# A change to a kernel

A Trainium2 kernel in Tile. Each change is traced through the code before it is run; then its result is given, and at the end why.

## The inputs

From the reference program:

~~~python
D_MODEL = 2048
BATCH = 1
SEQ = 256
DEPTH = 2
CHUNK = 64
Q_BLOCK = 128
D_MIX = D_MODEL
D_ATT = D_MIX // 2
D_SSM = D_MIX - D_ATT
N_HEADS = 8
HEAD_DV = D_ATT // N_HEADS
HEAD_DK = HEAD_DV // 2
SSM_GROUP = 16
N_GROUPS = D_SSM // SSM_GROUP
STATE = 64
N_BUCKETS = 32
MAX_DISTANCE = 128
EPS = 1e-6
NEG_INF = -1e30
D_IN = 4 * D_ATT + 2 * D_SSM
kernel_name = "hybrid_diffattn_s5_parallel_heads"
_drawn_inputs = setup_inputs
def setup_inputs(seed: int = 0) -> dict:
    key = jax.random.key(seed)
    ks = jax.random.split(key, 20)
    f32 = jnp.float32
    nrm = lambda k, shape, s: jax.random.normal(k, shape, f32) * s
    x = jax.random.normal(ks[0], (BATCH, SEQ, D_MODEL), f32)
    rel_bias = nrm(ks[1], (N_BUCKETS, N_HEADS), 0.1)
    pre_norm_g = 1.0 + nrm(ks[2], (DEPTH, D_MODEL), 0.02)
    post_norm_g = 1.0 + nrm(ks[3], (DEPTH, D_MODEL), 0.02)
    w_in = nrm(ks[4], (DEPTH, D_MODEL, D_IN), D_MODEL ** -0.5)
    lambda_q1 = nrm(ks[5], (DEPTH, HEAD_DK), 0.1)
    lambda_k1 = nrm(ks[6], (DEPTH, HEAD_DK), 0.1)
    lambda_q2 = nrm(ks[7], (DEPTH, HEAD_DK), 0.1)
    lambda_k2 = nrm(ks[8], (DEPTH, HEAD_DK), 0.1)
    subln_g = 1.0 + nrm(ks[9], (DEPTH, HEAD_DV), 0.02)
    ssm_a_re = -0.5 + nrm(ks[10], (DEPTH, N_GROUPS, STATE), 0.01)
    ssm_a_im = (math.pi * jnp.arange(STATE, dtype=f32))[None, None, :] + nrm(ks[11], (DEPTH, N_GROUPS, STATE), 0.01)
    ssm_log_dt = jax.random.uniform(ks[12], (DEPTH, N_GROUPS), f32, math.log(1e-3), math.log(1e-1))
    ssm_b_re = nrm(ks[13], (DEPTH, N_GROUPS, STATE, SSM_GROUP), (2 * SSM_GROUP) ** -0.5)
    ssm_b_im = nrm(ks[14], (DEPTH, N_GROUPS, STATE, SSM_GROUP), (2 * SSM_GROUP) ** -0.5)
    ssm_c_re = nrm(ks[15], (DEPTH, N_GROUPS, SSM_GROUP, STATE), (2 * STATE) ** -0.5)
    ssm_c_im = nrm(ks[16], (DEPTH, N_GROUPS, SSM_GROUP, STATE), (2 * STATE) ** -0.5)
    ssm_d = nrm(ks[17], (DEPTH, D_SSM), 1.0)
    w_glu = nrm(ks[18], (DEPTH, D_SSM, 2 * D_SSM), D_SSM ** -0.5)
    w_out = nrm(ks[19], (DEPTH, D_MIX, D_MODEL), D_MIX ** -0.5)
    return {"x": x, "rel_bias": rel_bias, "pre_norm_g": pre_norm_g, "post_norm_g": post_norm_g,
            "w_in": w_in, "lambda_q1": lambda_q1, "lambda_k1": lambda_k1,
            "lambda_q2": lambda_q2, "lambda_k2": lambda_k2, "subln_g": subln_g,
            "ssm_a_re": ssm_a_re, "ssm_a_im": ssm_a_im, "ssm_log_dt": ssm_log_dt,
            "ssm_b_re": ssm_b_re, "ssm_b_im": ssm_b_im, "ssm_c_re": ssm_c_re,
            "ssm_c_im": ssm_c_im, "ssm_d": ssm_d, "w_glu": w_glu, "w_out": w_out}
def setup_inputs(seed=0):
    import zlib
    import numpy as np
    out = dict(_drawn_inputs(seed))
    spreads = {}
    factors = {'subln_g': 2.802,
     'ssm_a_re': 8.0,
     'ssm_b_re': 3.039,
     'ssm_b_im': 3.097,
     'ssm_c_re': 3.063,
     'ssm_c_im': 3.01}
    for name, (base, spread) in spreads.items():
        noise = np.random.default_rng([zlib.crc32(name.encode()), seed]).standard_normal(out[name].shape)
        drawn = base * np.exp(spread * noise) if base else spread * noise
        out[name] = __import__('jax').numpy.asarray(drawn.astype(out[name].dtype))
    for name, factor in factors.items():
        out[name] = (out[name] * factor).astype(out[name].dtype)
    return out
~~~

## The kernel

This version passes the check below. Parts that the changes do not touch are left out, as marked.

~~~python
import math
from collections import deque
from contextlib import ExitStack
import concourse.bass as bass
import concourse.tile as tile
from concourse import mybir
from concourse._compat import with_exitstack
from concourse.masks import make_identity
F32 = mybir.dt.float32
F32R = mybir.dt.float32r
I32 = mybir.dt.int32
AF = mybir.ActivationFunctionType
ALU = mybir.AluOpType
AX = mybir.AxisListType
DEPTH = 2
D = 2048
HEADS = 8
NPAIR = 32
EPS = 1e-6
NK = 3.0 / 16.0
DK = math.sqrt(D)
NEG = -1e30
MAGIC = 12582912.0
SC = 70
# ... lines 25 to 27 left out
TB = 38
PG = 1
CAP = 1500.0
RES = 0.0
SA = 51
SD = 2
SB = (75, 65)
SE = (2, 2)
PB = (80, 79)
PD = (1, 1)
F0 = 7
EB = 400
W3 = 4
WB = 1
LT = 6
LB = 2
SX = 144
NA = 2
TPS = ([(0, 1024), (1024, 1024)], [(0, 512), (512, 768), (1280, 768)])
WY = 2
UB = 1500
YS = (3, 3)
GELU_C = math.sqrt(2.0 / math.pi)
BUCKET_STARTS = [0, 1, 2, 3, 4, 5, 6, 7, 8, 12, 16, 23, 32, 46, 64, 91]
COL = {"q": 0, "k": 1024, "v": 2048, "za": 3072, "u": 4096, "zs": 5120}
@with_exitstack
def hybrid_trunk(ctx: ExitStack, tc, x, rel_bias, pre_norm_g, post_norm_g, w_in, lambda_q1, lambda_k1,
# ... lines 55 to 57 left out
    V, A, P, G, SY = nc.vector, nc.scalar, nc.tensor, nc.gpsimd, nc.sync
    cp = ctx.enter_context(tc.tile_pool(name="cp", bufs=1))
    rp = ctx.enter_context(tc.tile_pool(name="rp", bufs=1))
    wp = ctx.enter_context(tc.tile_pool(name="wp", bufs=5))
    sp = ctx.enter_context(tc.tile_pool(name="sp", bufs=3))
    tp = ctx.enter_context(tc.tile_pool(name="tp", bufs=3))
    t5 = ctx.enter_context(tc.tile_pool(name="t5", bufs=2))
    ty = ctx.enter_context(tc.tile_pool(name="ty", bufs=1))
    scp = ctx.enter_context(tc.tile_pool(name="sc", bufs=1))
    st = ctx.enter_context(tc.tile_pool(name="st", bufs=2))
    pa = ctx.enter_context(tc.tile_pool(name="pa", bufs=4, space=bass.MemoryType.PSUM))
    pb = ctx.enter_context(tc.tile_pool(name="pb", bufs=4, space=bass.MemoryType.PSUM))
    dp = ctx.enter_context(tc.tile_pool(name="dp", bufs=1, space=bass.MemoryType.DRAM))
    def R(i, name, dt=F32):
        return rp.tile([128, 2048], dt, tag=f"r{i}", name=name)
    def side(name):
        return pb.tile([128, 512], F32, tag="side", name=name)
    def acc(name):
        return pa.tile([128, 512], F32, tag="acc", name=name)
    def tmp(name):
        return tp.tile([128, 256], F32, tag="tmp", name=name)
    def tmp5(name):
        return t5.tile([128, 512], F32, tag="tmp5", name=name)
    load = [0.0]
    pload = [0.0]
    def tpose(o, i, idn):
        P.transpose(o, i, idn)
        pload[0] += 0.85 * i.shape[0]
    def cost(o):
        n = 1
        for d in o.shape[1:]:
            n *= d
        load[0] += 68 + n / 0.96
        return 68 + n / 0.96
    def mm4(o, l, r, start, stop):
        n, m = r.shape[-1], l.shape[-1]
        pload[0] += max(4 * n, 512) / 2.4 / (128 // max(m, 32)) * (1.0 if m > 64 else 1.7)
        mm(o, l, r, start, stop)
    def mm(o, l, r, start, stop):
        P.matmul(o, lhsT=l, rhs=r, start=start, stop=stop, skip_group_check=True)
    def tt(o, a, b, op):
        V.tensor_tensor(o, a, b, op=op)
        return cost(o)
    def mul(o, a, b):
        return tt(o, a, b, ALU.mult)
    def stt(o, a, s, b, op0, op1):
        V.scalar_tensor_tensor(out=o, in0=a, scalar=s, in1=b, op0=op0, op1=op1)
        return cost(o)
    def ts(o, a, s1, s2, op0, op1=None):
        if op1 is None:
            V.tensor_scalar(o, a, s1, None, op0=op0)
        else:
            V.tensor_scalar(o, a, s1, s2, op0=op0, op1=op1)
        return cost(o)
    def act(o, i, f, **kw):
        A.activation(out=o, in_=i, func=f, **kw)
    ident = cp.tile([128, 128], F32, name="ident")
    ones = cp.tile([128, 128], F32, name="ones")
    eye16 = cp.tile([128, 16], F32, name="eye16")
    bias = cp.tile([128, HEADS, 256], F32, name="bias")
    prm = cp.tile([128, 50], F32, name="prm")
    apow = cp.tile([128, 2, 64, 4], F32, name="apow")
    a4s = cp.tile([128, 2, 64], F32, name="a4s")
    cf = cp.tile([128, 2, 64], F32, name="cf")
    nlam = cp.tile([128, 2], F32, name="nlam")
    rbc = cp.tile([128, 256], F32, name="rbc")
    rst = cp.tile([128, 2, 2], F32, name="rst")
    ssx = cp.tile([128, 2, 5], F32, name="ssx")
    sso = cp.tile([128, 2, 5], F32, name="sso")
    t0t = cp.tile([128, 8, 64], F32, name="t0t")
    kt = cp.tile([128, 4, 2, 64], F32, name="kt")
    tabs = dp.tile([128, 3072], F32, name="tabs")
    tab = dp.tile([8, 384], F32, name="tab")
    uds = dp.tile([128, 2048], F32, name="uds")
    xsave = dp.tile([256, D], F32, name="xsave")
# ... lines 133 to 139 left out
    for l in range(DEPTH):
        chunks += [(l, "U4", n) for n in range(4)] + [(l, "u", b) for b in range(4, 8)]
        for seg in ("q", "k"):
            chunks += [(l, seg, b) for b in range(8)]
        for n in range(2):
            for seg in ("v", "za"):
                chunks += [(l, seg, 4 * n + j) for j in range(4)]
        for seg, n in (("zs", 8), ("glu", 8), ("out", 16)):
            chunks += [(l, seg, b) for b in range(n)]
    NCH = len(chunks)
    LAYER = NCH // DEPTH
    raw = {}
    split = {}
    def emit_dma(hs):
        if hs >= 2 * NCH:
            return
        l, seg, b = chunks[hs // 2]
        h = hs % 2
        t = wp.tile([128, 1024], F32, tag="raw", name="raw")
        raw[hs] = t
        if seg in ("u", "q", "k"):
            c0 = COL[seg] + 128 * b
            src = w_in_v[l][:, 8 * h:8 * h + 8, c0:c0 + 128]
        elif seg == "glu":
            k0, c0 = 4 * (b % 2) + 2 * h, 1024 * (1 - b // 2 % 2) + 512 * (b // 4)
            src = w_glu_v[l][:, k0:k0 + 2, c0:c0 + 512]
        elif seg == "U4":
            src = w_in_v[l][:, 4 * b + 2 * h:4 * b + 2 * h + 2, COL["u"]:COL["u"] + 512]
        elif seg == "out":
            k0, c0 = 4 * (b % 4) + 2 * h, 512 * (b // 4)
            src = w_out_v[l][:, k0:k0 + 2, c0:c0 + 512]
        else:
            k0, c0 = 4 * (b % 4) + 2 * h, COL[seg] + 512 * (b // 4)
            src = w_in_v[l][:, k0:k0 + 2, c0:c0 + 512]
        tv = t.rearrange("p (k c) -> p k c", k=src.shape[1])
        if hs == 0:
            for kk in range(2):
                SY.dma_start(out=tv[:, kk], in_=src[:, kk])
        else:
            SY.dma_start(out=tv, in_=src)
    weave = deque()
    late = {}
    urgent = deque()
    def fill(budget, force=False):
        while (budget > 0 and weave) or (urgent and (force or budget > 0)):
            if urgent:
# ... lines 186 to 195 left out
    def emit_hi(hs, halves=False):
# ... lines 197 to 202 left out
        elif hs == 2 * LAYER - LB:
            hold = rp.tile([128, 2048], F32R, tag="U", name="hold")
            hi = hold[:, 0:1024]
            late[hs] = hold[:, 1024:2048]
        else:
            hi = sp.tile([128, 1024], F32R, tag="hi", name="hi")
        for p in range(1 + halves):
            c = slice(512 * p, 512 * p + 512) if halves else slice(0, 1024)
            act(hi[:, c], raw[hs][:, c], AF.Copy)
        split[hs] = (hi, None)
    def emit_lo(hs, budget, halves=False):
# ... lines 214 to 216 left out
        lo = late[hs] if hs in late else sp.tile([128, 1024], F32R, tag="lo", name="lo")
        hf = hi.bitcast(F32)
        if (weave and budget > 0) or urgent:
            budget = UB if urgent else budget
            fill(budget / 3)
            for p in range(2):
                c = slice(512 * p, 512 * p + 512)
                tt(lo[:, c], src[:, c], hf[:, c], ALU.subtract)
                fill(budget / 3)
        elif halves:
            for p in range(2):
                c = slice(512 * p, 512 * p + 512)
                tt(lo[:, c], src[:, c], hf[:, c], ALU.subtract)
        else:
            tt(lo, src, hf, ALU.subtract)
        split[hs] = (hi, lo)
    def newton_ops(o, v, n, i=0):
        y = st.tile([128, n], F32, tag=f"nwy{n}{i}", name="nwy")
        h = st.tile([128, n], F32, tag=f"nwh{n}{i}", name="nwh")
        yield ts(y.bitcast(I32), v.bitcast(I32), -0.5, float(0x5F380000), ALU.mult, ALU.add)
        yield mul(h, y, y)
        yield mul(h, h, v)
        yield stt(h, h, -10.0 / 3.0, h, ALU.add, ALU.mult)
        yield ts(v, v, 9.0 / 64.0, None, ALU.mult)
        yield stt(y, h, 5.0, y, ALU.add, ALU.mult)
        yield mul(h, y, y)
        yield mul(h, h, v)
        yield stt(o, h, -3.0, y, ALU.add, ALU.mult)
    def newton(o, v, n):
        for _ in newton_ops(o, v, n):
            pass
    S = {}
    gens = []
    starts = {}
    def at(hs, g):
        starts.setdefault(hs, []).append(g)
    waiting = {}
    def advance(g):
        waiting.pop(g, None)
        try:
            r = next(g)
            if r:
                waiting[g] = r
        except StopIteration:
            gens.remove(g)
    def run_first(hs):
        gens.extend(starts.pop(hs, []))
        for g in list(gens):
            if g not in waiting:
                advance(g)
    def run_second():
        room = 4
        again = True
        while again:
            again = False
            for g in list(gens):
                if waiting.get(g, 9) <= room:
                    room -= waiting[g]
                    advance(g)
                    again = True
    def until(key):
        while key not in S:
            yield
# ... lines 280 to 293 left out
    def params_gen():
# ... lines 295 to 309 left out
        def T(nm):
            names.setdefault(nm, len(names))
            return w[:, names[nm]]
        act(T("ar"), ps[:, 0:64], AF.Copy)
        act(T("ai"), ps[:, 64:128], AF.Copy)
        act(T("ld"), ps[:, 128:192], AF.Copy)
        act(bt[0:8, 1024:1344], ps[0:8, 192:512], AF.Copy)
        act(bt[0:8, 1344:1408], ps2[0:8, 0:64], AF.Copy)
        act(prm[:, 32:50], ps2[:, 64:82], AF.Copy)
        weave.append(params_ops(T, bt))
        SY.dma_start(out=tab, in_=bt[0:8, 1024:1408])
# ... lines 321 to 335 left out
    def both(*gs):
        gs = list(gs)
        while gs:
            for g in list(gs):
                try:
                    yield next(g)
                except StopIteration:
                    gs.remove(g)
    def params_ops(T, bt):
# ... lines 345 to 360 left out
        def trig_ops():
            t, n, r, x2, s, c = T("tt"), T("tn"), T("tr"), T("x2"), T("sn"), T("cs")
            yield ts(t, T("th"), 1.0 / (2 * math.pi), MAGIC, ALU.mult, ALU.add)
            yield ts(n, t, MAGIC, None, ALU.subtract)
# ... lines 365 to 389 left out
        def cf_ops():
            yield ts(T("nr"), pr[0], 1.0, None, ALU.subtract)
            yield mul(T("den"), T("ar"), T("ar"))
            yield mul(T("d2"), T("ai"), T("ai"))
            yield tt(T("den"), T("den"), T("d2"), ALU.add)
            V.reciprocal(out=T("den"), in_=T("den"))
            yield cost(T("den"))
            for o, p, q, op in ((0, T("nr"), pi[0], ALU.add), (1, pi[0], T("nr"), ALU.subtract)):
                yield mul(T("d2"), p, T("ar"))
                yield mul(T("d3"), q, T("ai"))
                yield tt(T("d2"), T("d2"), T("d3"), op)
                yield mul(cf[:, o], T("d2"), T("den"))
        def pow_ops():
            for e, s, o in ((1, 0, 0), (2, 1, 0), (3, 1, 1)):
                yield mul(T("p2"), pr[s], pr[o])
                yield mul(T("p3"), pi[s], pi[o])
                yield tt(pr[e], T("p2"), T("p3"), ALU.subtract)
                yield mul(T("p2"), pr[s], pi[o])
                yield mul(T("p3"), pi[s], pr[o])
                yield tt(pi[e], T("p2"), T("p3"), ALU.add)
        yield from both(cf_ops(), pow_ops())
        V.tensor_copy(a4s[:, 1], pi[3])
# ... lines 412 to 419 left out
        act(le, le, AF.Exp)
        yield tt(bt[0:2, 1794:1795], le[:, 1:2], le[:, 0:1], ALU.subtract)
        yield ts(bt[0:2, 1796:1798], ident[0:2, 0:2], bt[0:2, 1794:1795], None, ALU.mult)
        S["lam"] = True
    def prep_gen(l, slots):
        K = f"{l}"
# ... lines 426 to 442 left out
        for a in range(2):
            for hb in range(2):
# ... lines 445 to 450 left out
                for d in range(2):
                    rows = slice(64 * d, 64 * d + 64)
                    act(cmv[rows, 16 * hb:16 * hb + 16, a, 16 * d:16 * d + 16], psv[rows, :, d], AF.Copy,
                        scale=1.0 if a == 0 else -1.0)
                    act(ccv[rows, a, 16 * hb:16 * hb + 16], psv[rows, :, d], AF.Copy)
        yield from until("pw")
        while l and not S["zfree"]:
            yield
        if l == 0:
            zb = rp.tile([128, 4096], F32, tag="big", name="zb")
# ... lines 461 to 477 left out
        yield
        act(t0t, ps.rearrange("p (b q) -> p b q", b=8), AF.Copy)
        yield
        dd = tcn[:, 896:1024].rearrange("p (b c) -> p b c", b=8)
        mul(dd, eye16.unsqueeze(1).to_broadcast([128, 8, 16]), dsk[l].unsqueeze(2).to_broadcast([128, 8, 16]))
        tt(t0t[:, :, 48:64], t0t[:, :, 48:64], dd, ALU.add)
        S["cmfree" + K] = True
        if l:
# ... lines 486 to 492 left out
        for b0 in range(0, 8, nb):
# ... lines 494 to 504 left out
            for b, ps in zip(range(b0, b0 + nb), pss):
                psv = ps.rearrange("p (h a g q) -> p h a g q", h=2, a=2, g=2)
                wv = wi[b // 4].rearrange("p (b h r a q) -> p b h r a q", b=4, h=2, r=2, a=2)[:, b % 4]
                for r in range(2):
                    for g in range(2):
                        act(wv[64 * g:64 * g + 64, :, r], psv[64 * r:64 * r + 64, :, :, g], AF.Copy)
            if l and b0 == WB - 1:
                for _ in range(WY):
# ... lines 513 to 515 left out
    def z_ops(l, bv, zt, tcn):
        cfl = [cf[:, a, 32 * l:32 * l + 32] for a in range(2)]
        apl = [apow[:, a, 32 * l:32 * l + 32, :] for a in range(2)]
        for hf in range(2):
# ... lines 520 to 527 left out
            yield mul(t, bi, ci)
            yield tt(zl[:, 0], zl[:, 0], t, ALU.subtract)
            yield mul(zl[:, 1], bi, cr)
            yield mul(t, br, ci)
            yield tt(zl[:, 1], zl[:, 1], t, ALU.add)
            z0 = [zl[:, a].unsqueeze(2).to_broadcast([128, 16, 3, 16]) for a in range(2)]
            ap = [apl[a][:, ms, 0:3][:, :, ::-1].unsqueeze(3).to_broadcast([128, 16, 3, 16]) for a in range(2)]
            t = tcn[:, 0:768].rearrange("p (m e c) -> p m e c", e=3, c=16)
            yield mul(zv[:, 0, :, 0:3], z0[0], ap[0])
            yield mul(t, z0[1], ap[1])
            yield tt(zv[:, 0, :, 0:3], zv[:, 0, :, 0:3], t, ALU.subtract)
            yield mul(zv[:, 1, :, 0:3], z0[1], ap[0])
            yield mul(t, z0[0], ap[1])
            yield tt(zv[:, 1, :, 0:3], zv[:, 1, :, 0:3], t, ALU.add)
        S[f"z{l}"] = True
    def g_ops(l, ccv, tcn, gslots):
# ... lines 544 to 547 left out
        for hf in range(2):
# ... lines 549 to 555 left out
            yield mul(tg, cc[1], ap[1])
            yield tt(gv[:, :, 0], gv[:, :, 0], tg, ALU.subtract)
            yield mul(gv[:, :, 1], cc[0], ap[1])
            yield mul(tg, cc[1], ap[0])
# ... lines 560 to 563 left out
    def build(l, m):
# ... lines 565 to 571 left out
        for i in range(2):
            k = 2 * m + i
            act(S["hthi"][:, k], pss[i][:, 256 * i:256 * i + 256], AF.Copy, scale=pre_g[l][:, k:k + 1])
        for i in range(2):
            k = 2 * m + i
            stt(S["htlo"][:, k], pss[i][:, 256 * i:256 * i + 256], pre_g[l][:, k:k + 1],
                S["hthi"].bitcast(F32)[:, k], ALU.mult, ALU.subtract)
    def rstd_gen(l):
        xt = S["xt"]
        for n in range(4):
# ... lines 582 to 584 left out
            yield
        dg = tmp("dg")
        def ops():
            v = st.tile([128, 2], F32, tag="nv", name="nv")
            V.tensor_reduce(out=v, in_=ssx, axis=AX.X, op=ALU.add)
            yield 70
            yield from newton_ops(rst[:, 0], v, 2)
            yield ts(rst[:, 1], rst[:, 0], -0.5 * NK * DK, None, ALU.mult)
            yield ts(rst[:, 0], rst[:, 0], -NK * DK, None, ALU.mult)
            for t in range(2):
                yield ts(dg[:, 128 * t:128 * t + 128], ident, rst[:, 0, t:t + 1], None, ALU.mult)
            S[f"rst{l}"] = True
# ... lines 597 to 600 left out
        mm4(ps[:, 0:256], ones, dg, True, True)
        act(rbc, ps[:, 0:256], AF.Copy)
        S[f"rbc{l}"] = True
        yield
    def u_store(b0):
        cut = lambda t: t.rearrange("p (m b c) -> p m (b c)", m=4, b=8)[:, :, 64 * b0:64 * b0 + 256]
        SY.dma_start(out=cut(uds), in_=cut(S["u"]))
    def u_load(b0):
        src = uds.rearrange("(q g n) (m r) -> g m n q r", q=4, g=2, m=4)
        dst = S["U"].rearrange("p (q b) c -> p q (b c)", q=4)
        c = slice(64 * b0, 64 * b0 + 256)
        for g in range(2):
            for m in range(4):
                r = 64 * g + 16 * m
                SY.dma_start(out=dst[r:r + 16, :, c], in_=src[g, m, :, :, c])
    def toep_gen(l):
        S["t0"] = R(0, "t0").rearrange("p (j k i q c) -> p j k i q c", j=4, k=2, i=4, q=4)
        G.memset(S["t0"], 0.0)
        yield from until(f"cmfree{l}")
        yield 1
        ps = side("psu")
        for j in range(4):
            tpose(ps[:, 128 * j:128 * j + 128], t0t[:, 2 * j:2 * j + 2].rearrange("p k c -> p (k c)"), ident)
        yield
        for g in range(2):
            act(kt[:, :, g].rearrange("p j (q c) -> p j q c", q=4),
                ps.rearrange("p (j q g c) -> p j q g c", j=4, q=4, g=2)[:, :, :, g], AF.Copy)
        tv = S["t0"].rearrange("p j k i q c -> p j k i (q c)")
        yield
        for i in range(4):
            yield
            for g in range(2):
                for k in range(2):
                    SY.dma_start(out=tv[64 * g:64 * g + 16 * i + 16, :, k, i], in_=kt[64 * k + 48 - 16 * i:64 * k + 64, :, g])
        yield
    def s_gen(l):
        yield from until(f"wi{l}")
        H = rp.tile([128, 2, NPAIR, 64], F32, tag="big", name="H")
        S["H"] = H
        G.memset(H[:, :, :, 0:1], 0.0)
        U = S["U"]
        for b0 in range(0, 8, 2):
            while b0 >= 4 and not S["u2"]:
                yield
            yield 2
            pss = [side("pss") for _ in range(2)]
            for b, ps in zip((b0, b0 + 1), pss):
                wi = S[f"wi{l}"][b // 4]
                for q in range(4):
                    for a in range(2):
                        for g in range(2):
                            rows = slice(64 * g, 64 * g + 64)
                            c = 256 * a + 64 * q
                            mm4(ps[rows, c:c + 64], wi[rows, b % 4, 2 * q + a], U[rows, 8 * q + b], True, True)
            yield
            for b, ps in zip((b0, b0 + 1), pss):
                psv = ps.rearrange("p (a q c) -> p a q c", a=2, q=4)
                act(H[:, :, 4 * b:4 * b + 4, 1:64], psv[:, :, :, 0:63], AF.Copy)
        yield
        weave.append(scan_ops(l))
    def scan_ops(l):
        H = S["H"]
        ar = apow[:, 0, 32 * l:32 * l + 32, 3].unsqueeze(1).to_broadcast([128, 2, 32])
        ai = a4s[:, :, 32 * l:32 * l + 32]
        for s in range(2, 64):
            t1 = scp.tile([128, 2, 32], F32, tag="sc1", name="sc1")
            t2 = scp.tile([128, 2, 32], F32, tag="sc2", name="sc2")
            yield mul(t1, H[:, :, :, s - 1], ar) + SC
            yield mul(t2, H[:, ::-1, :, s - 1], ai)
            yield tt(t1, t1, H[:, :, :, s], ALU.add) + SC
            yield tt(H[:, :, :, s], t1, t2, ALU.add) + SC
        S[f"h{l}"] = True
    def y_gen(l, j):
        H, U = S["H"], S["U"]
# ... lines 675 to 679 left out
        py = [side("psy"), side("psz")]
        for q in range(4):
            for a in range(3):
                for k in range(2):
                    b = 2 * j + k
                    for g in range(2):
                        rows = slice(64 * g, 64 * g + 64)
                        po = py[g][64 * k:64 * k + 64, 64 * q:64 * q + 64]
                        if a < 2:
                            mm(po, H[rows, a, 4 * b + q], gc[rows, k, q, a], a == 0, False)
                        else:
                            mm(po, U[rows, 8 * q + b], S["t0"][rows, j, k, :, q], False, True)
                        pload[0] += 45
        S[f"ym{l}{j}"] = True
        yield
        yt = ty.tile([128, 1024], F32, tag="y", name="y")
        y, sq = yt[:, 0:512], yt[:, 512:1024]
        for g in range(2):
            pv = py[g][:, 0:256].rearrange("p (q i c) -> p i q c", q=4, i=4)
            cut = lambda t: t.rearrange("p (i q g c) -> p i q g c", q=4, i=4, g=2)[:, :, :, g]
            act(cut(y), pv, AF.Copy)
            act(cut(sq), pv, AF.Square, scale=math.sqrt(0.044715))
        stt(sq, sq, 1.0, y, ALU.add, ALU.mult)
# ... lines 703 to 714 left out
        yield
        hv = S["ghi"].rearrange("p (b c i) -> p i b c", b=8, i=4)[:, :, 2 * j:2 * j + 2]
        lv = S["glo"].rearrange("p (b c i) -> p i b c", b=8, i=4)[:, :, 2 * j:2 * j + 2]
        yv = pg.rearrange("p (i b c) -> p i b c", i=4, b=2)
        act(hv, yv, AF.Copy)
        tt(lv, yv, hv.bitcast(F32), ALU.subtract)
        S[f"y{l}{j}"] = True
    BLK = (slice(256, 384), slice(0, 256))
    def soft_gen(l, h):
        q, k = S["q"], S["k"]
        if h == 0:
            S["att"] = R(2, "att")
            S["as"] = st.tile([128, 3, 16], F32, tag="as", name="as")
# ... lines 728 to 734 left out
            for m in range(2):
                rows = slice(64 * m, 64 * m + 64)
                mm4(lg[m][:, o:o + n], q[rows, 256 * h + 128 * t:256 * h + 128 * t + 128], k[rows, 256 * h:256 * h + n], True, True)
        yield
        mx = st.tile([128, 4], F32, tag="mx", name="mx")
        sm = st.tile([128, 4], F32, tag="sm", name="sm")
        for m, p in enumerate((w_, e_)):
            for b, bb in enumerate((slice(128, 256), slice(0, 256))):
                V.tensor_tensor_reduce(out=p[:, BLK[b]], in0=lg[m][:, BLK[b]], in1=bias[:, h, bb], op0=ALU.add,
                                       op1=ALU.min, scale=-1.0, scalar=3e38, accum_out=mx[:, 2 * m + b:2 * m + b + 1])
                cost(p[:, BLK[b]])
        for m, p in enumerate((w_, e_)):
            for b in range(2):
                j = 2 * m + b
                act(p[:, BLK[b]], p[:, BLK[b]], AF.Exp, scale=-1.0, bias=mx[:, j:j + 1], accum_out=sm[:, j:j + 1])
        yield
        rc = s1[:, 0:2, 2 * h:2 * h + 2]
        V.reciprocal(out=rc, in_=sm.rearrange("p (m b) -> p m b", m=2))
        load[0] += 72
        cc = st.tile([128, 2], F32, tag="cc", name="cc")
        stt(cc, sm[:, 0:2], nlam[:, l:l + 1], rc[:, 1], ALU.mult, ALU.mult)
        for b in range(2):
            stt(w_[:, BLK[b]], e_[:, BLK[b]], cc[:, b:b + 1], w_[:, BLK[b]], ALU.mult, ALU.add)
        S[f"w{l}{h}"] = True
    def pv_gen(l, h):
        yield from until(f"w{l}{h}")
        v, za, s1 = S["v"], S["za"], S["as"]
        w_ = S["att"][:, 384 * (h % 4):384 * (h % 4) + 384]
        yield 1
        ps = side("pwt")
        for j in range(3):
            tpose(ps[:, 128 * j:128 * j + 128], w_[:, 128 * j:128 * j + 128], ident)
        yield
        wt = scp.tile([128, 384], F32, tag="wt", name="wt")
        act(wt, ps[:, 0:384], AF.Copy)
        yield 1
        po = side("po")
        vv = v.rearrange("p (t c) -> p t c", t=2)[:, :, 128 * h:128 * h + 128]
        mm4(po[:, 0:128], wt[:, 256:384], vv[:, 0], True, True)
        mm4(po[:, 128:256], wt[:, 0:128], vv[:, 0], True, False)
        mm4(po[:, 128:256], wt[:, 128:256], vv[:, 1], False, True)
        yield
        for b in range(2):
            j = tmp("junk")
            act(j[:, 0:128], po[:, 128 * b:128 * b + 128], AF.Square, accum_out=s1[:, 2, 2 * h + b:2 * h + b + 1])
        zv = za.rearrange("p (t c) -> p t c", t=2)[:, :, 128 * h:128 * h + 128]
        mul(zv, zv, po[:, 0:256].rearrange("p (t c) -> p t c", t=2))
        S[f"att{l}{h}"] = True
        if h % 4 == 3:
            w = slice(2 * (h - 3), 2 * (h - 3) + 8)
            sc = st.tile([128, 8], F32, tag=f"scal{h // 4}", name="scal")
            lam_init = 0.8 - 0.6 * math.exp(-0.3 * l)
            def ops():
                a = st.tile([128, 8], F32, tag="a8", name="a8")
                yield mul(a, s1[:, 2, w], s1[:, 0, w])
                yield stt(a, a, 1.0 / 128, s1[:, 0, w], ALU.mult, ALU.mult)
                yield ts(a, a, EPS, None, ALU.add)
                yield from newton_ops(sc, a, 8)
                yield stt(sc, sc, -NK * (1.0 - lam_init), s1[:, 0, w], ALU.mult, ALU.mult)
                yield mul(sc.rearrange("p (h t) -> p h t", t=2), sc.rearrange("p (h t) -> p h t", t=2),
                          rst[:, 1].unsqueeze(1).to_broadcast([128, 4, 2]))
                S[f"scal{l}{h // 4}"] = sc
            yield
            urgent.append(ops())
    def attfin_gen(l, h):
        yield from until(f"scal{l}{h // 4}")
        sc = S[f"scal{l}{h // 4}"]
        za = S["za"]
        for t in range(2):
            c = slice(1024 * t + 128 * h, 1024 * t + 128 * h + 128)
            act(za[:, c], za[:, c], AF.Copy, scale=sc[:, 2 * (h % 4) + t:2 * (h % 4) + t + 1])
        yield
        yield 1
        ps = side("psf")
        for t in range(2):
            tpose(ps[:, 128 * t:128 * t + 128], za[:, 1024 * t + 128 * h:1024 * t + 128 * h + 128], ident)
        yield
        act(S["mxhi"][:, h], ps[:, 0:256], AF.Copy, scale=subg[l])
        stt(S["mxlo"][:, h], ps[:, 0:256], subg[l], S["mxhi"].bitcast(F32)[:, h], ALU.mult, ALU.subtract)
        yield
    def evac(l, seg, b, ac):
        if seg in ("U4", "u"):
            yield from until(f"rbc{l}")
            for j, a in enumerate(ac):
                bb = j if seg == "U4" else b
                o = S["u"].rearrange("p (m b c) -> p b c m", m=4, b=8)[:, bb]
                mul(o, a[:, 0:256].rearrange("p (c m) -> p c m", m=4),
                    rbc.rearrange("p (c m) -> p c m", m=4))
        elif seg in ("q", "k"):
            stt(S[seg][:, 256 * b:256 * b + 256], ac[0][:, 0:256], 0.125 if seg == "q" else 1.0, rbc, ALU.mult, ALU.mult)
        elif seg == "v":
            for t in range(2):
                c0 = 1024 * t + 512 * (b // 4)
                act(S["v"][:, c0:c0 + 512], ac[t], AF.Copy, scale=rst[:, 0, t:t + 1])
        elif seg in ("za", "zs"):
            th = []
            for t in range(2):
                th.append(tmp5("th"))
                act(th[t], ac[t], AF.Tanh, scale=rst[:, 1, t:t + 1])
            yield
            for t in range(2):
                c0 = 1024 * t + 512 * (b // 4)
                stt(S[seg][:, c0:c0 + 512], th[t], 1.0, ac[t], ALU.add, ALU.mult)
        elif seg == "glu":
            n = b // 4
            if b % 4 == 1:
                S["th"] = [tmp5("thg") for _ in range(2)]
                for t in range(2):
                    act(S["th"][t], ac[t], AF.Tanh, scale=0.25)
                yield
                for t in range(2):
                    c0 = 1024 * t + 512 * n
                    stt(S["th"][t], S["th"][t], 1.0, S["zs"][:, c0:c0 + 512], ALU.add, ALU.mult)
            else:
                g = S["th"]
                for t in range(2):
                    stt(g[t], ac[t], rst[:, 1, t:t + 1], g[t], ALU.mult, ALU.mult)
                yield
                for p in range(2):
                    yield 1
                    ps = side("psm")
                    for i in range(2):
                        for t in range(2):
                            c = 128 * (2 * p + i)
                            tpose(ps[:, 256 * i + 128 * t:256 * i + 128 * t + 128], g[t][:, c:c + 128], ident)
                    k = 8 + 4 * n + 2 * p
                    psv = ps.rearrange("p (i c) -> p i c", i=2)
                    act(S["mxhi"][:, k:k + 2], psv, AF.Copy, scale=0.25)
                    stt(S["mxlo"][:, k:k + 2], psv, 0.25, S["mxhi"].bitcast(F32)[:, k:k + 2], ALU.mult, ALU.subtract)
        elif seg == "out":
            n = b // 4
            for t in range(2):
                j = tmp5("junk")
                act(j, ac[t], AF.Square, accum_out=sso[:, t, n:n + 1])
            if n == 3:
                for t in range(2):
                    act(S["mg"][:, t, 1536:2048], ac[t], AF.Copy, scale=-NK * DK)
                return
            for t in range(2):
                stt(S["mg"][:, t, 512 * n:512 * n + 512], ac[t], -NK * DK, S["pg"][:, 512 * n:512 * n + 512], ALU.mult, ALU.mult)
        yield
    def main(hs, only=None):
        i, h = divmod(hs, 2)
        l, seg, b = chunks[i]
        hi, lo = split[hs]
        if seg == "U4":
            if i % LAYER == 0 and h == 0:
                S["acc"] = [acc(f"ac{j}") for j in range(4)]
            hv = hi.rearrange("p (k c) -> p k c", k=2)
            lv = lo.rearrange("p (k c) -> p k c", k=2)
            def one(kk, j):
                k = 4 * b + 2 * h + kk
                o = S["acc"][j][:, 0:256]
                c = slice(128 * j, 128 * j + 128)
                mm(o, hv[:, kk, c], S["hthi"][:, k], k == 0, False)
                mm(o, hv[:, kk, c], S["htlo"][:, k], False, False)
                mm(o, lv[:, kk, c], S["hthi"][:, k], False, k == 15)
            if b == 3 and h == 1:
                for j in range(4):
                    for kk in range(2):
                        one(kk, j)
            else:
                for kk in range(2):
                    for j in range(4):
                        one(kk, j)
            done = b == 3 and h == 1
        elif seg in ("u", "q", "k"):
            if h == 0:
                S["acc"] = [side("acu") if i % LAYER == 4 else acc("ac")]
            o = S["acc"][0][:, 0:256]
            hv = hi.rearrange("p (k c) -> p k c", k=8)
            lv = lo.rearrange("p (k c) -> p k c", k=8)
            for kk in range(8):
                k = 8 * h + kk
                mm(o, hv[:, kk], S["hthi"][:, k], k == 0, False)
                mm(o, hv[:, kk], S["htlo"][:, k], False, False)
                mm(o, lv[:, kk], S["hthi"][:, k], False, k == 15)
            done = h == 1
        else:
            nb = 2 if seg == "glu" else 4
            if b % nb == 0 and h == 0:
                S["acc"] = [acc("ac0"), acc("ac1")]
            hv = hi.rearrange("p (k c) -> p k c", k=2)
            lv = lo.rearrange("p (k c) -> p k c", k=2)
            if seg == "glu":
                assert f"y{l}{(2 * b + h) % 4}" in S
                ah, al = (S[n].rearrange("p (k c) -> p k c", k=8) for n in ("ghi", "glo"))
            else:
                ah, al = (S["mxhi"], S["mxlo"]) if seg == "out" else (S["hthi"], S["htlo"])
            done = b % nb == nb - 1 and h == 1
            kl = 4 * nb - 1
            if only is not None:
                done = False
                order = ((0, only), (1, only))
            else:
                order = ((0, 0), (1, 0), (0, 1), (1, 1)) if done else ((0, 0), (0, 1), (1, 0), (1, 1))
            for kk, t in order:
                k = 4 * (b % nb) + 2 * h + kk
                o = S["acc"][t]
                c = slice(128 * t, 128 * t + 128)
                mm(o, ah[:, k, c], hv[:, kk], k == 0, False)
                mm(o, ah[:, k, c], lv[:, kk], False, False)
                mm(o, al[:, k, c], hv[:, kk], False, k == kl)
        if done:
            S["done"] = evac(l, seg, b, S["acc"])
    def norm_ops(t):
        v = st.tile([128, 1], F32, tag=f"nv{t}", name="nv")
        V.tensor_reduce(out=v, in_=sso[:, t], axis=AX.X, op=ALU.add)
        yield
        yield from newton_ops(S["rs2"][:, t:t + 1], v, 1, t)
    def rowend(t):
        j = tmp5("junk")
        act(j, S["acc"][t], AF.Square, accum_out=sso[:, t, 3:4])
        act(S["mg"][:, t, 1536:2048], S["acc"][t], AF.Copy, scale=-NK * DK)
        for _ in norm_ops(t):
            pass
    def late_mg(eng, ts=(0, 1)):
        for t in ts:
            eng.tensor_tensor(S["mg"][:, t, 1536:2048], S["mg"][:, t, 1536:2048], S["pg"][:, 1536:2048], op=ALU.mult)
    def add_ops(l, t, pieces, store):
        xt, mg = S["xt"], S["mg"]
        for c0, n in pieces:
            c = slice(c0, c0 + n)
            stt(xt[t][:, c], mg[:, t, c], S["rs2"][:, t:t + 1], xt[t][:, c], ALU.mult, ALU.add)
            if store:
                dst = out[0] if l == DEPTH - 1 else xsave
                SY.dma_start(out=dst[128 * t:128 * t + 128, c], in_=xt[t][:, c])
            yield
    def residual(l, c0, n):
        for t in range(2):
            for _ in add_ops(l, t, [(c0, n)], True):
                pass
    def hooks(l, s):
        if s == 1:
            at(cur[0], rstd_gen(l))
        if s == 8:
            S["u"] = R(0, "u")
        if s == 17:
            S["q"] = R(5, "q")
            S["k"] = R(6, "k")
        if s == 48:
            S["v"] = R(7, "v")
            S["za"] = R(1, "za")
        if s == 81:
            S["zs"] = R((3, 8)[l], "zs")
        if s == 96:
            S["mxhi"] = rp.tile([128, 16, 256], F32R, tag="hthi", name="mxhi")
            S["mxlo"] = rp.tile([128, 16, 256], F32R, tag="htlo", name="mxlo")
        if s == 104:
            S["pg"] = R(7, "pg")
            SY.dma_start(out=S["pg"], in_=post_norm_g[l].unsqueeze(0).to_broadcast([128, D]))
        if s == 112:
            S["mg"] = rp.tile([128, 2, D], F32, tag="big", name="mg")
        if s == 96 and l + 1 < DEPTH:
            S["prep"] = prep_gen(l + 1, (8, (8, 2), (4, 3)))
            at(cur[0], S["prep"])
        if s == 124:
            S["xt"] = [R(0, "xt0"), R(1, "xt1")]
            for t in range(2):
                src = x[0] if l == 0 else xsave
                SY.dma_start(out=S["xt"][t], in_=src[128 * t:128 * t + 128])
        if s == 11:
            S["U"] = rp.tile([128, NPAIR, 64], F32, tag="U", name="U")
        if s in (11, 17):
            u_store(0 if s == 11 else 4)
        if s in (12, 18):
            u_load(0 if s == 12 else 4)
        if s == 15:
            at(cur[0], s_gen(l))
        if s == 21:
            at(cur[0], toep_gen(l))
        S["u2"] = s >= 20
        S["zfree"] = s >= 113
        S["wfree"] = l > 0
        for h in range(8):
            if s == (SA + SD * h if h < 4 else SB[l] + SE[l] * (h - 4)):
                at(cur[0], soft_gen(l, h))
            if s == (63 + h if h < 4 else PB[l] + PD[l] * (h - 4)):
                at(cur[0], pv_gen(l, h))
        for j in range(4):
            if s == Y0[l] + YS[l] * j:
                at(cur[0], y_gen(l, j))
        for h in range(8):
            if s == 96 + h:
                at(cur[0], attfin_gen(l, h))
    def warm(n):
        w = acc("warm")
        for _ in range(n):
            mm(w[:, 0:128], ones, ones, True, True)
    cur = [0]
    BUDS = (2250.0, 2200.0)
    BUDL = 2100.0
    with tc.manual_schedule():
        V.memset(ones, 1.0)
        make_identity(nc, ident)
        V.memset(ssx[:, :, 4:5], EPS * D)
        V.memset(sso[:, :, 4:5], EPS * D)
        S["xt"] = [R(0, "xt0"), R(1, "xt1")]
        def load_x(n):
            for t in range(2):
                SY.dma_start(out=S["xt"][t][:, 512 * n:512 * n + 512], in_=x[0, 128 * t:128 * t + 128, 512 * n:512 * n + 512])
        act(cf[:, 0, 0:2], ones[:, 0:2], AF.Tanh)
        load_params()
        load_x(0)
        emit_dma(0)
        emit_dma(1)
        load_x(1)
        emit_dma(2)
        load_x(2)
        emit_dma(3)
        emit_dma(4)
        load_x(3)
        warm(6)
        ps = side("psg")
        P.transpose(ps[:, 0:32], S["pt"][0:32, 0:128], ident[0:32, 0:32])
        act(prm[:, 0:32], ps[:, 0:32], AF.Copy)
        warm(W1)
        at(PG, params_gen())
        at(2, prep_gen(0, (3, (1, 7), (4, 8))))
        S["done"] = None
        bal = 0.0
        for hs in range(2 * NCH):
            cur[0] = hs
            i, h = divmod(hs, 2)
            l, s = divmod(hs, 2 * LAYER)
            load[0] = pload[0] = 0.0
            if s == 0:
                if S["done"] is not None:
                    for _ in S["done"]:
                        pass
                    S["done"] = None
                if l:
                    S["rs2"] = st.tile([128, 2], F32, tag="rs2", name="rs2")
                    rowend(0)
                    for _ in add_ops(l - 1, 0, [(0, 512)], False):
                        pass
                    for q in range(hs - LB, hs):
                        main(q, 1)
                S["hthi"] = rp.tile([128, 16, 256], F32R, tag="hthi", name="hthi")
                S["htlo"] = rp.tile([128, 16, 256], F32R, tag="htlo", name="htlo")
                if l:
                    S["wfree"] = True
                    for _ in range(NA):
                        advance(S["prep"])
                    warm(W3)
                    rowend(1)
                    for _ in add_ops(l - 1, 1, [(0, 256), (256, 256)], False):
                        pass
                build(l, 0)
                if not l:
                    emit_hi(0, True)
                    emit_lo(0, 0, True)
                build(l, 1)
                if l:
                    for t in range(2):
                        SY.dma_start(out=xsave[128 * t:128 * t + 128, 0:512], in_=S["xt"][t][:, 0:512])
                    residual(l - 1, 512, 256)
                else:
                    emit_hi(1)
                    emit_lo(1, 0)
                    emit_dma(5)
                    warm(W2)
            emit_dma(hs + 6)
            if S["done"] is not None:
                gens.insert(0, S["done"])
                S["done"] = None
            hooks(l, s)
            if hs + 2 not in split:
                emit_hi(hs + 2)
            if l and 1 <= s <= 3:
                residual(l - 1, 512 * s + 256, 256)
                if s == 1:
                    late_mg(V)
                if s < 3:
                    residual(l - 1, 512 * s + 512, 256)
            run_first(hs)
            bal = min(bal, CAP) + (BUDL if not l and s >= 44 else BUDS[l]) + pload[0] - load[0] - 1130
            load[0] = 0.0
            emit_lo(hs + 2, 0 if s >= SX else min(bal, EB) if s < F0 else bal - RES)
            bal -= max(0.0, load[0] - 1130)
            held = hs in late or 2 * LAYER - LB <= hs < 2 * LAYER
            main(hs, 0 if held else None)
            pload[0] = 0.0
            run_second()
            bal += pload[0]
            if s < 6:
                build(l, s + 2)
        S["rs2"] = st.tile([128, 2], F32, tag="rs2", name="rs2")
        for t in range(2):
            if t:
                for q in range(2 * NCH - LT, 2 * NCH):
                    main(q, 1)
            rowend(t)
            late_mg(G, (t,))
            for _ in add_ops(DEPTH - 1, t, TPS[t], True):
                pass
        assert not gens and not weave and not starts, (gens, weave, starts)
_INS = ["x", "rel_bias", "pre_norm_g", "post_norm_g", "w_in", "lambda_q1", "lambda_k1", "lambda_q2", "lambda_k2",
        "subln_g", "ssm_a_re", "ssm_a_im", "ssm_log_dt", "ssm_b_re", "ssm_b_im", "ssm_c_re", "ssm_c_im", "ssm_d",
        "w_glu", "w_out"]
_OUTS = [((1, 256, 2048), "float32")]
def _onehot(np):
    o = np.zeros((32, 384), np.float32)
    for r in range(383):
        rel = r - 255
        n = abs(rel)
        b = max(i for i, s in enumerate(BUCKET_STARTS) if s <= n)
        o[b + (16 if rel > 0 else 0), r] = 1.0
    return o
def kernel(**inputs):
    import numpy as _np
    import concourse.bacc as _bacc
    import concourse.tile as _tile
    from concourse import mybir as _mybir
    from concourse.bass_utils import run_bass_kernel_spmd as _run
    nc = _bacc.Bacc("TRN2", target_bir_lowering=False, num_devices=1)
    arrays, args = {}, []
    for name in _INS:
        a = _np.ascontiguousarray(inputs[name])
        arrays[f"in_{name}_dram"] = a
        args.append(nc.dram_tensor(f"in_{name}_dram", a.shape, _mybir.dt.from_np(a.dtype), kind="ExternalInput").ap())
    a = _onehot(_np)
    arrays["in_onehot_dram"] = a
    args.append(nc.dram_tensor("in_onehot_dram", a.shape, _mybir.dt.from_np(a.dtype), kind="ExternalInput").ap())
    for i, (shape, dtype) in enumerate(_OUTS):
        dt = _mybir.dt.from_np(_np.dtype(dtype))
        args.append(nc.dram_tensor(f"out_{i}_dram", shape, dt, kind="ExternalOutput").ap())
# ... lines 1162 to 1166 left out
~~~

## The check

Each version is built for the chip and then run in the instruction-level simulator with its race detector on. The run must end, and the outputs must be finite and agree with the reference within bounds. A version can fail by a data race, a semaphore race, a deadlock, NaN or inf, wrong values, a read of memory that it has not written, or a refusal by the build. The simulator fills memory that was never written with NaN and refuses most reads of bytes that still belong to an earlier tile. Tile gives a tile its slot at its first write; tiles of one tag take their slots in the order in which the code first writes them, while other ready work may be reordered; a deadlock over slots is found when the kernel is built.

## Change 1, to the kernel above

~~~diff
--- before.py
+++ after.py
@@ -813,6 +813,10 @@
         stt(S["mxlo"][:, h], ps[:, 0:256], subg[l], S["mxhi"].bitcast(F32)[:, h], ALU.mult, ALU.subtract)
         yield
     def evac(l, seg, b, ac):
+        if seg in ("u", "q", "k"):
+            j = tmp("join")
+            tt(j, ac[0][:, 0:256], ac[0][:, 256:512], ALU.add)
+            ac = [j]
         if seg in ("U4", "u"):
             yield from until(f"rbc{l}")
             for j, a in enumerate(ac):
@@ -904,10 +908,10 @@
             o = S["acc"][0][:, 0:256]
             hv = hi.rearrange("p (k c) -> p k c", k=8)
             lv = lo.rearrange("p (k c) -> p k c", k=8)
+            full = S["acc"][0].rearrange("p (a c) -> p a c", a=2)
             for kk in range(8):
                 k = 8 * h + kk
-                mm(o, hv[:, kk], S["hthi"][:, k], k == 0, False)
-                mm(o, hv[:, kk], S["htlo"][:, k], False, False)
+                mm(full, hv[:, kk], S["ht"][:, k], k == 0, False)
                 mm(o, lv[:, kk], S["hthi"][:, k], False, k == 15)
             done = h == 1
         else:
@@ -978,8 +982,8 @@
         if s == 81:
             S["zs"] = R((3, 8)[l], "zs")
         if s == 96:
-            S["mxhi"] = rp.tile([128, 16, 256], F32R, tag="hthi", name="mxhi")
-            S["mxlo"] = rp.tile([128, 16, 256], F32R, tag="htlo", name="mxlo")
+            mx = rp.tile([128, 16, 2, 256], F32R, tag="ht", name="mx")
+            S["mxhi"], S["mxlo"] = mx[:, :, 0], mx[:, :, 1]
         if s == 104:
             S["pg"] = R(7, "pg")
             SY.dma_start(out=S["pg"], in_=post_norm_g[l].unsqueeze(0).to_broadcast([128, D]))
@@ -1070,8 +1074,8 @@
                         pass
                     for q in range(hs - LB, hs):
                         main(q, 1)
-                S["hthi"] = rp.tile([128, 16, 256], F32R, tag="hthi", name="hthi")
-                S["htlo"] = rp.tile([128, 16, 256], F32R, tag="htlo", name="htlo")
+                S["ht"] = rp.tile([128, 16, 2, 256], F32R, tag="ht", name="ht")
+                S["hthi"], S["htlo"] = S["ht"][:, :, 0], S["ht"][:, :, 1]
                 if l:
                     S["wfree"] = True
                     for _ in range(NA):
~~~

### Trace

1. The hunks, in order.
 - `evac`: for "u", "q" and "k" it adds `j = tmp("join")` (SBUF, tag "tmp", 3 slots, 1 KiB per partition). It also adds one VectorE add of accumulator columns 0:256 and 256:512, and rebinds `ac` to `[j]`.
 - `main`, branch "u"/"q"/"k": two matmuls of N = 256 into `o` become one of N = 512 into `full`, the whole 2 KiB bank. The `lv` matmul stays on `o`.
 - `hooks`, s == 96: `mxhi` and `mxlo` become strided views of one tile [128, 16, 2, 256], tag "ht".
 - The s == 0 block: `hthi` and `htlo` become views of one tile of the same tag, also named `S["ht"]`.

2. Does the wide matmul have legal shapes? `S["ht"][:, k]` is [128, 2, 256], with 512 contiguous F32R elements. `full` comes from `pa.tile([128, 512], F32)` or `side("acu")`, and is [128, 2, 256], 512 fp32 = 2048 bytes. That is exactly one bank, and 512 is the moving limit. The stationary operand `hv[:, kk]` is 128 columns. Shapes agree.

3. Does accumulation stay right? Take h = 0, kk = 0, so k = 0: the `full` matmul has start true, which clears the bank's bits and overwrites all 512 columns. The `lv` matmul with start false then adds to columns 0:256, whose bits were just set. At k = 7, `full` adds to both halves. At h = 1, kk = 7, k = 15: `full` adds with stop false, then `lv` adds to `o` with stop true. Columns 256:512 never see a stop. The Trainium skill, on its page "PSUM — Partial Sum Buffer", says `last_mm` has no observable effect, and `mm` passes `skip_group_check=True`. Left half: hi·xhi + lo·xhi; right half: hi·xlo. Their sum equals the old three terms, so the arithmetic is sound provided both halves are really added.

4. Who writes `S["ht"]` before its first read? `build(l, m)` writes `S["hthi"][:, k]` by activation and `S["htlo"][:, k]` by `stt`. These are views of planes 0 and 1 of the same tile. `build` runs for m = 0, 1 at s = 0 and for m = s + 2 at s = 0..5, so k reaches 15 at s = 5. The first "u" chunk is index 4, s = 8. All 16 k are written by then. The left-out lines of `build` are only its head.

5. Do the views support the uses that remain? `S["hthi"].bitcast(F32)[:, k]` now acts on a strided access pattern with an unchanged element size. `hi.bitcast(F32)`, with `hi = hold[:, 0:1024]`, shows a bitcast of a slice rather than of a tile. `S["mxhi"][:, k:k + 2]` is [128, 2, 256] with step 512, matching `psv`. In `main`, `ah[:, k, c]` is [128, 128], contiguous. No shape breaks.

6. Can tag "ht" (one slot in `rp`) deadlock? A layer has 4 + 4 + 16 + 16 + 8 + 8 + 16 = 72 chunks, 144 half steps. The "zs" chunks are 40 to 47, s = 80..95, and they hold the last reads of `ht`. The first `mx` write is in `attfin_gen`, started at s = 96, after those reads on the page. In layer 1, `ht` is first written by `build(l, 0)`, after `main(q, 1)` for the held steps, which are the last readers of `mx`. Both orders point forward. Space is unchanged: 2 × 16 KiB before, 32 KiB now.

7. Can "join" starve tag "tmp"? `join` is written on the generator's first step and read after `until(f"rbc{l}")` for "u", or at once for "q" and "k". The "u" chunk at index 4 takes `side("acu")`. Index 5 takes `acc("ac")` at s = 10, and the four "acc" slots are held by U4 until its `evac` passes the same `until`. That suggests `rbc` is emitted about then. At most a join or two would sit beside `dg`, within 3 slots. The left-out lines of `rstd_gen` keep this from being exact; no cycle is visible.

8. The added load: `tt` counts 68 + 256/0.96, about 335 ns, for 20 chunks per layer (4 "u", 8 "q", 8 "k"), about 6.7 us of weave budget. Does this push `scan_ops` past the `assert f"y{l}{(2 * b + h) % 4}" in S` at the glu steps? The start constants `Y0` and the head of `y_gen` are left out, so this stays an open risk and is not a finding.

9. Are the operands of the new add legal? `tt(j, ac[0][:, 0:256], ac[0][:, 256:512], ALU.add)` becomes `V.tensor_tensor(o, a, b, op=op)`. `ac` is `S["acc"]`, from pool `pa` or `pb`, both `space=bass.MemoryType.PSUM`. Both tensor inputs are therefore in PSUM. The output `j` is SBUF, which is fine. The same Trainium skill page states that a VectorE instruction may take at most one tensor input from PSUM, and that with two the chip reads the second as zeros without an error. Neither input is a pointer scalar, and the instruction is not one of the exempted pairs.

10. Do other printed VectorE calls take two PSUM inputs? `mul(zv, zv, po...)`, `stt(S[seg]..., th[t], 1.0, ac[t], ...)` and the `tensor_tensor_reduce` with `lg` and `bias` each take one. In `y_gen` the bank is first copied by `act(cut(y), pv, AF.Copy)`. So the join is the only printed instruction with a pair.

11. What follows from the join? It is traced for all 20 chunks of each layer, so no schedule avoids it. If the builder checks the operand rule, construction ends at the first "u" evacuation, s = 10 of layer 0. If it is let through and the second operand reads as zero, `j` holds only hi·xhi + lo·xhi. The hi·xlo term is then lost from u (blocks 4 to 7), q and k: finite, with an error the size of the F32R rounding of the activations.

12. Weighing: matmul shapes, accumulation, first writes and slot order close. The delayed weave stays open but uncertain. The certain fault is two PSUM tensor inputs on one VectorE add, an operand form the hardware does not allow. The forecast is a refusal at build over that instruction, with wrong values as the alternative if nothing checks it.

Verdict before the run: the build refuses it (chance of passing: 13 in 100).

### Result

The version was refused by the build.

~~~text
AssertionError: tensor_tensor: in0 and in1 cannot both be in PSUM; an instruction reads at most one non-scalar input from PSUM (copy one to SBUF first)
  line 266, in run_first: advance(g)
  line 257, in advance: r = next(g)
  line 818, in evac: tt(j, ac[0][:, 0:256], ac[0][:, 256:512], ALU.add)
  line 99, in tt: V.tensor_tensor(o, a, b, op=op)
~~~

## Trying a fix

Step 9 found this fault: the message's in0 and in1 are the two halves of `ac[0]` in line 818 of `evac`. To keep this two-input add, one half must reach SBUF first; `act` can copy it into `j`. No other printed VectorE call pairs PSUM inputs.

~~~diff
--- before.py
+++ after.py
@@ -816,5 +816,6 @@
         if seg in ("u", "q", "k"):
             j = tmp("join")
-            tt(j, ac[0][:, 0:256], ac[0][:, 256:512], ALU.add)
+            act(j, ac[0][:, 256:512], AF.Copy)
+            V.tensor_tensor(j, ac[0][:, 0:256], j, op=ALU.add)
             ac = [j]
         if seg in ("U4", "u"):
~~~

The add now reads one PSUM half and `j` in SBUF, writing `j` in place over identical elements, so all three products reach u, q and k. Calling `V.tensor_tensor` directly leaves `load` uncounted, so the weave order stays that of the passing version and the `assert` on y keys sees no delay. Remaining risks are the strided views, the never-stopped right half and three "tmp" slots; passing is likelier than not. Chance of passing: 77 in 100.

The patched version passed the check.

The run confirms that the add with one PSUM input builds and that the outputs agree with the reference within the check's bounds; that all three products are in the sum follows from the code. The patched version was not run on a chip. The patch cures the fault and keeps the wide matmul. It gives up the weave's accounting for the join, since the direct `V.tensor_tensor` is left out of `load`. Copying columns 0:256 into `j` and adding columns 256:512 to it would meet the same rule; that form was not run.

## Why change 1 failed

A VectorE instruction may take at most one tensor input from PSUM; the PSUM page of the Trainium skill states it, and the builder enforces it. Before the change the matmul with `S["htlo"]` added its product into the same columns `o` as the other two. TensorE thus formed the whole sum, and `evac` read one PSUM operand beside `rbc` in SBUF.

The trace in hindsight. The forecast was right. Step 9 decided it, by following both inputs of the new add to a PSUM pool. Step 11 placed the first occurrence at s = 10 of layer 0, which the call chain through `run_first` fits.

The failing version stopped too early to test step 7 (starving "tmp") and step 8 (the glu `assert`), which rested partly on left-out lines. The patched version keeps the `join` tile, and it built and ran, so step 7's doubt did not come true there. It leaves the add uncounted, so step 8's doubt about a delayed weave was removed rather than tested. Step 12's alternative of wrong values was not run, because the build refused first.

To carry over. When a VectorE instruction takes two tensor inputs, as the add of a split accumulator does, check the memory of both: at most one may come from PSUM, and pointer scalars do not count. Where both lie in PSUM, copying one to SBUF first is one cure.
